# A change to a kernel

A Trainium2 kernel in raw Bass. Each change is traced through the code before it is run; then its result is given, and at the end why.

## The inputs

From the reference program:

~~~python
D_MODEL = 1024
BATCH = 1
SEQ = 2048
DEPTH = 1
HEAD_DIM = 64
ATTN_GROUPS = ((128, 1), (512, 4), (2048, 16))
N_ATTN_GROUPS = len(ATTN_GROUPS)
HEADS_PER_GROUP = 8
N_ATTN_HEADS = N_ATTN_GROUPS * HEADS_PER_GROUP
ATTN_OUT_WIDTH = HEADS_PER_GROUP * HEAD_DIM
QKV_WIDTH = 3 * N_ATTN_HEADS * HEAD_DIM
BLOCK = 128
REL_BUCKETS = 32
REL_MAX_DIST = 2048
SSM_WIDTH = D_MODEL // 2
SSM_GROUP = 16
SSM_GROUPS = SSM_WIDTH // SSM_GROUP
SSM_STATE = 64
IN_WIDTH = QKV_WIDTH + SSM_WIDTH + 2 * D_MODEL
N_EXPERTS = 32
TOP_K = 4
D_FF = D_MODEL
SWIGLU_LIMIT = 7.0
SWIGLU_ALPHA = 1.702
EPS = 1e-6
kernel_name = "hybrid_dilated_attn_s5_moe_block"
~~~

The reference program's inputs, by name, type and shape:

~~~text
x: float32 [1, 2048, 1024]
g_mix: float32 [1, 1024]
w_in: float32 [1, 1024, 7168]
q_gain: float32 [1, 3, 64]
k_gain: float32 [1, 3, 64]
rel_bias: float32 [32, 24]
ssm_a_re: float32 [1, 32, 64]
ssm_a_im: float32 [1, 32, 64]
ssm_log_dt: float32 [1, 32]
ssm_b_re: float32 [1, 32, 64, 16]
ssm_b_im: float32 [1, 32, 64, 16]
ssm_c_re: float32 [1, 32, 16, 64]
ssm_c_im: float32 [1, 32, 16, 64]
ssm_d: float32 [1, 512]
w_glu: float32 [1, 512, 512]
b_glu: float32 [1, 512]
w_attn_proj: float32 [1, 512, 1024]
w_ssm_proj: float32 [1, 512, 1024]
w_out: float32 [1, 1024, 1024]
g_ffn: float32 [1, 1024]
w_router: float32 [1, 1024, 32]
b_router: float32 [1, 32]
w_gate_up: float32 [1, 32, 1024, 2048]
b_gate_up: float32 [1, 32, 2048]
w_down: float32 [1, 32, 1024, 1024]
b_down: float32 [1, 32, 1024]
~~~

## The kernel

This version passes the check below. Parts that the changes do not touch are left out, as marked.

~~~python
# ... lines 1 to 3 stand in the diff
from concourse import mybir
ALU = mybir.AluOpType
ACT = mybir.ActivationFunctionType
AX = mybir.AxisListType
F32 = mybir.dt.float32
F32R = mybir.dt.float32r
I32 = mybir.dt.int32
U32 = mybir.dt.uint32
ds = bass.ds
P = 128
D = 1024
KD = D // P
S = 2048
NT = S // P
DH = 64
GROUPS = ((128, 1), (512, 4), (2048, 16))
HG = 8
AW = HG * DH
NFT = AW // P
QKV = 3 * len(GROUPS) * AW
EPS = 1e-6
CH = 512
NCH = S // CH
NBLK = CH // P
MASKED = 1e30
BUCKETS, MAX_DIST = 32, 2048
STEPS_W = 384
RW = DH + 2
SW = 512
SG, SC, SN = 32, 16, 64
PAIRS = SG // 2
TS = 16
NC = S // TS
NE = 32
TOPK = 4
FF = 1024
# ... lines 40 to 46 stand in the diff
SLOTS = NE * REGION + LARGE
DUMP = S + LARGE
# ... lines 49 to 54 stand in the diff
        self.nc, self.ctx, self.tag, self.taken, self.cleared = nc, ctx, tag, [], []
        ctx.callback(self.give_back)
    def sb(self, name, shape, dt=F32):
        return self.ctx.enter_context(self.nc.sbuf_tensor(f"{self.tag}_{name}", list(shape), dt))
    def ps(self, name, shape=(P, 512), dt=F32):
        return self.ctx.enter_context(self.nc.psum_tensor(f"{self.tag}_{name}", list(shape), dt))
    def sem(self, name):
        self.taken.append(self.nc.alloc_semaphore(f"{self.tag}_{name}"))
        return self.taken[-1]
    def give_back(self):
        for sem in self.cleared:
            self.nc.release_semaphore(sem)
        Tools.used = Tools.used + self.taken
    def clear_used(self, pool):
        for sem in Tools.used:
            pool.sem_clear(sem)
        self.cleared, Tools.used = Tools.used, []
    def sems(self, names):
        return [self.sem(n) for n in names.split()]
class Steps:
    def __init__(self, eng, sem, base=0):
        self.eng, self.sem, self.base, self.n = eng, sem, base, 0
    def __call__(self, ins):
        self.n += 1
        ins.then_inc(self.sem, 1)
        self.eng.wait_ge(self.sem, self.base + self.n)
def stop_until(eng, sem, value, tick):
    eng.wait_ge(sem, value)
    eng.sem_inc(tick, 1)
def on_rows(row, n):
    return row.rearrange("(a w) -> a w", a=1).to_broadcast([n, row.shape[0]])
def make_constants(nc, ident, upper, ones):
    with ExitStack() as ctx:
        t_ = Tools(nc, ctx, "cst")
# ... lines 89 to 101 left out
def project(nc, x, g_row, w_in, ident, ssm, rel_bias, onehot, prm, rho, s5_d, rows_d, rep_d, u_d, qkv_d, gate_d,
# ... lines 103 to 112 left out
    NG = len(GROUPS)
# ... lines 114 to 124 left out
    with ExitStack() as ctx:
# ... lines 126 to 144 left out
        (g_in, ss_ready, ms_ready, rms_ready, rstd_ready, h_ready, turned, hh_ready, hl_ready, wh_ready, wl_ready,
         w_free, mm, o_ready, summed, sq_ready, hss_ready, hms_ready, hrms_ready, hrstd_ready) = t_.sems(
            "g_in ss_ready ms_ready rms_ready rstd_ready h_ready turned hh_ready hl_ready wh_ready wl_ready "
            "w_free mm o_ready summed sq_ready hss_ready hms_ready hrms_ready hrstd_ready")
# ... lines 149 to 157 left out
        def place(t, at, *shape):
            n = int(np.prod(shape))
            v = t[:, at:at + n]
# ... lines 161 to 170 left out
        hot = [t[0:BUCKETS + 1, at:at + STEPS_W] for t, at in ((xt[0], 128), (xt[1], 0), (xt[1], 512))]
        rows = [t[0:HG, at:at + STEPS_W] for t, at in ((xt[2], 0), (xt[2], 512), (gb, 0))]
# ... lines 173 to 187 left out
        before = [sum(k == Q for k in kinds[:n]) for n in range(len(kinds) + 1)]
# ... lines 189 to 193 left out
        with nc.Block() as block:
            @block.gpsimd
            def _(pool):
                t_.clear_used(pool)
                go = Steps(pool, step_p)
                pool.wait_ge(turned, 2 * NT)
# ... lines 200 to 234 left out
            def _(sp):
# ... lines 236 to 242 left out
                def load_x(b):
                    if b >= XR:
                        sp.wait_ge(turned, 2 * (b - XR) + 2)
# ... lines 246 to 258 left out
                def load_maps():
                    sp.wait_ge(turned, 2 * NT)
# ... lines 261 to 345 left out
            def _(pe):
                def turn(b):
                    pe.wait_ge(h_ready, b + 1)
                    for h in range(2):
# ... lines 350 to 354 left out
                        last.then_inc(turned, 1)
# ... lines 356 to 415 left out
            def _(act):
                act.dma_start(gb[:, :], on_rows(g_row, P)).then_inc(g_in, 16)
# ... lines 418 to 429 left out
                def high(b):
                    for h in range(2):
                        act.wait_ge(turned, 2 * b + h + 1)
# ... lines 433 to 444 left out
                def leave(n):
# ... lines 446 to 454 left out
                    else:
# ... lines 456 to 461 left out
                        act.activation(ot[n % OR][:, :], po[n % OB][:, :],
                                       ACT.Sigmoid if kind == GATE else ACT.Copy).then_inc(o_ready, 1)
# ... lines 464 to 473 left out
                for m in range(NM):
                    for t in range(NT):
# ... lines 476 to 487 left out
                        if (m, t) == (MAPS, 9):
                            act.wait_ge(decay_known, 1)
                            act.activation(rho[:, :], lre, ACT.Exp, scale=float(TS)).then_inc(rho_ready, 1)
                leave(NM * NT - 1)
            @block.vector
            def _(dve):
                tt, tsc, stt = dve.tensor_tensor, dve.tensor_scalar, dve.scalar_tensor_tensor
                def mean(b):
# ... lines 496 to 499 left out
                    tt(ms[:, z], ss[:, 2 * (b % 2):2 * (b % 2) + 1], ss[:, 2 * (b % 2) + 1:2 * (b % 2) + 2],
                       ALU.add).then_inc(summed, 1)
                    dve.wait_ge(summed, b + 1)
                    tsc(ms[:, z], ms[:, z], 1.0 / D, EPS, ALU.mult, ALU.add).then_inc(ms_ready, 1)
                def normalise(b):
# ... lines 505 to 508 left out
                    if b == 0:
                        dve.wait_ge(g_in, 16)
                    stt(xt[b % XR][:, :], xt[b % XR][:, :], rstd[:, z], gb[:, :], ALU.mult, ALU.mult).then_inc(h_ready, 1)
                def low(b):
                    for h in range(2):
                        part = (slice(None), slice(4 * h, 4 * h + 4), slice(b * P, (b + 1) * P))
                        dve.wait_ge(hh_ready, 2 * b + h + 1)
                        tt(hl[part], pt[h][:, :].rearrange("p (k n) -> p k n", k=4), hh[part].bitcast(F32),
# ... lines 517 to 555 left out
                def maps():
                    t4 = vv[8:12]
# ... lines 558 to 566 left out
                    for c in (C1, C2, C3):
                        go(stt(vv[1], vv[2], -c, vv[1], ALU.mult, ALU.add))
# ... lines 569 to 575 left out
                    for k in (5, 4, 3, 2):
                        cmul(vv[4], vv[5], vv[0], vv[1], vv[2], vv[3], t4)
                        tsc(vv[2], vv[4], 1 / k, 1.0, ALU.mult, ALU.add)
                        go(tsc(vv[3], vv[5], 1 / k, None, ALU.mult))
                    cmul(vv[4], vv[5], vv[0], vv[1], vv[2], vv[3], t4)
                    for _ in range(HALVINGS):
                        stt(t4[0], vv[4], 2.0, vv[4], ALU.add, ALU.mult)
                        tt(t4[1], vv[5], vv[5], ALU.mult)
                        go(stt(t4[2], vv[4], 1.0, vv[5], ALU.add, ALU.mult))
                        tt(vv[4], t4[0], t4[1], ALU.subtract)
                        go(tsc(vv[5], t4[2], 2.0, None, ALU.mult))
                    er, ei = vv[4][:, one], vv[5][:, one]
                    s4 = [t[:, one] for t in t4]
# ... lines 589 to 624 left out
                def table(b):
# ... lines 626 to 640 left out
                    dve.sem_inc(tab_ready, 1)
# ... lines 642 to 705 left out
def s5(nc, u_d, ident, rho, s5_d, y_out, loads):
# ... lines 707 to 712 left out
    with ExitStack() as ctx:
# ... lines 714 to 733 left out
        tab_in, map_in, cpad_in, f_in, y_stored = ([t_.sem(f"{n}{z}") for z in range(2)] for n in (
            "tab_in", "map_in", "cpad_in", "f_in", "y_stored"))
# ... lines 736 to 739 left out
        with nc.Block() as block:
            @block.sync
            def _(sp):
                tokens = u_d.rearrange("(p j) c -> p j c", j=TS)
                def load_tok(f):
                    parts = 2 if f == 0 else 1
                    for part in range(parts):
                        cols = slice(f * P + part * P // parts, f * P + (part + 1) * P // parts)
                        sp.dma_start(tok[:, :, cols], tokens[:, :, cols]).then_inc(half_in if part else tok_in[f], 16)
                def load_maps(b):
# ... lines 750 to 756 left out
                    sp.dma_start(tab[b % 2][:, :, :, :], tab_d[:, :, q, :]).then_inc(tab_in[b % 2], 16)
# ... lines 758 to 767 left out
                def store(b):
                    sp.wait_ge(o_saved, 4 * (b + 1))
                    sp.dma_start(y_out[:, b, :], yT[b % 2][:, :]).then_inc(y_stored[b % 2], 16)
# ... lines 771 to 790 left out
            def _(pool):
# ... lines 792 to 797 left out
                def order_half(h, loaded, done):
                    pool.wait_ge(loaded, 16)
                    pool.tensor_copy(ust[0][:, BP * h:BP * (h + 1), :, :],
                                     tok[:, :, h * P // 2:(h + 1) * P // 2].rearrange("p j (g c) -> p g j c", c=SC)).then_inc(done, 1)
# ... lines 802 to 917 left out
            def _(dve):
                tt, stt = dve.tensor_tensor, dve.scalar_tensor_tensor
                go = Steps(dve, step_v)
                def scan(b):
# ... lines 922 to 929 left out
                    dve.wait_ge(tab_in[z], 16 * (b // 2) + 16)
# ... lines 931 to 946 left out
                    for h in range(2):
                        rows = slice(SN * h, SN * (h + 1))
                        tt(st[z][rows, h, 0, :, 1:], rt[0][rows, :, 0:n], rt[1][rows, :, 0:n], ALU.subtract)
                        last = stt(st[z][rows, h, 1, :, 1:], rt[2][rows, :, 0:n], -1.0, rt[3][rows, :, 0:n], ALU.mult,
                                   ALU.subtract)
                    go(last)
                    dve.sem_inc(st_ready, 1)
# ... lines 954 to 969 left out
def bucket_onehot():
    hot = np.zeros((BUCKETS + 1, len(GROUPS), STEPS_W), np.float32)
    exact = BUCKETS // 2
    for g, (window, dilation) in enumerate(GROUPS):
        steps = 2 * P - 1 - np.arange(STEPS_W)
        inside = (steps >= 0) & (steps <= window // dilation)
        dist = np.clip(steps, 0, None) * dilation
# ... lines 977 to 985 left out
def attention(nc, qkv_d, gains, rep_d, ident, pieces, spare, early, rows0, y_src, att_d):
    NB, PR = 6, 3
    AO = 4
# ... lines 989 to 994 left out
    with ExitStack() as ctx:
        t_ = Tools(nc, ctx, "att")
        bias = [early[:, :].rearrange("p (h s) -> p h s", h=HG)]
        bias += [t_.sb(f"bias{g}", [P, HG, 2 * P]) for g in range(1, len(GROUPS))]
# ... lines 999 to 1023 left out
        with nc.Block() as block:
            @block.sync
            def _(sp):
# ... lines 1027 to 1032 left out
                def load_bias(g):
                    sp.dma_start(bias[g][:, :, :], shifted_bias(rep_d, g)).then_inc(bias_in[g], 16)
# ... lines 1035 to 1139 left out
            def _(act):
# ... lines 1141 to 1146 left out
                def probabilities(u):
                    n, j = divmod(u, PB)
                    off = first(n)
                    for e in range(2):
# ... lines 1151 to 1154 left out
                        act.activation(pp[u % 3][:, e, off:], sc[u % 3][:, e, off:], ACT.Exp, bias=ao[n % AO][:, h, DH:DH + 1],
                                       scale=-1.0, accum_out=ao[n % AO][:, h, DH + 1:DH + 2]).then_inc(p_ready, 1)
# ... lines 1157 to 1170 left out
            def _(dve):
# ... lines 1172 to 1179 left out
                def add_bias(u):
# ... lines 1181 to 1189 left out
                    for e in range(2):
                        h = 2 * j + e
                        dve.tensor_tensor_reduce(sc[u % 3][:, e, off:], sb[u % 3][:, e, off:],
                                                 bias[blocks[n][0]][:, h, off:], 1.0, MASKED, ALU.add, ALU.min,
# ... lines 1194 to 1209 left out
def mix(nc, ident, yT_d, att_d, gate_d, weights, b_glu, w_out, spare, early, rows0, x_rows, mixed_d):
    KA = AW // P
    NO = D // P
    NG = len(GROUPS)
    COMBINE_AT, TURN_AT, SPLIT_AT = ((2, 3, 4, 5), (0, 1, 3, 4)), ((3, 4, 5, 6), (1, 3, 4, 5)), (1, 0)
    GLU_AT = {2: (0, 1), 4: (2, 3)}
    GATED_AT, LOAD_AT = (3, 5), ((2, 3, 4, 5), (1, 2, 4, 5))
    GR, MR, OB = 3, 3, 4
    with ExitStack() as ctx:
# ... lines 1219 to 1225 left out
        sg = [spare[:, z * CH:(z + 1) * CH] for z in range(2)]
# ... lines 1227 to 1230 left out
        low, den, rden = ([spare[:, at + z * HG:at + (z + 1) * HG] for z in range(2)]
                          for at in (2 * CH + 2 * HG * n for n in range(3)))
        dif, wgt, part = ([spare[:, at + z * NG * HG:at + (z + 1) * NG * HG].rearrange("p (g h) -> p g h", g=NG)
                           for z in range(2)] for at in (2 * CH + 6 * HG + 2 * NG * HG * n for n in range(3)))
        comb, (m1, m2) = ([spare[:, at + n * AW:at + (n + 1) * AW] for n in range(2)] for at in (c_at, m_at))
# ... lines 1236 to 1241 left out
        (bg_in, y_in, yh_ready, yl_ready, glu_mm, sig, gated, y2h_ready, y2l_ready, step, added,
         dif_ready, w_ready, combined, turned, ah_ready, al_ready, mm, weighed_a, weighed_b, mx_ready, wo_in) = t_.sems(
            "bg_in y_in yh_ready yl_ready glu_mm sig gated y2h_ready y2l_ready step added "
            "dif_ready w_ready combined turned ah_ready al_ready mm weighed_a weighed_b mx_ready wo_in")
        with nc.Block() as block:
            @block.sync
            def _(sp):
# ... lines 1249 to 1278 left out
                for c in range(NCH):
                    for o in range(NO):
                        t = c * NO + o
                        at = LOAD_AT[c > 0]
                        if c + 1 < NCH and o in at and NBLK * (c + 1) + at.index(o) + 2 < NT:
                            load_att(NBLK * (c + 1) + at.index(o) + 2)
# ... lines 1285 to 1288 left out
                        if c == NCH - 1 and o < 4:
                            if o == 0:
                                sp.wait_ge(y2l_ready, KA * NCH)
                                sp.wait_ge(turned, NT)
# ... lines 1293 to 1305 left out
            def _(pe):
                def turn(n):
# ... lines 1308 to 1312 left out
                    last.then_inc(turned, 1)
                def glu(c, parts):
                    z = c % 2
                    for f in parts:
                        if KA * c + f >= 2:
                            pe.wait_ge(sig, KA * c + f - 1)
# ... lines 1319 to 1358 left out
            def _(act):
# ... lines 1360 to 1366 left out
                def sigmoid(c, f):
# ... lines 1368 to 1370 left out
                    act.activation(sg[f % 2][:, :], pg[f % 2][:, :], ACT.Sigmoid, bias=bg[:, f:f + 1]).then_inc(sig, 1)
# ... lines 1372 to 1381 left out
                def save(n):
                    act.wait_ge(turned, n + 1)
# ... lines 1384 to 1429 left out
            def _(dve):
# ... lines 1431 to 1435 left out
                def gate(c, f):
                    dve.wait_ge(sig, KA * c + f + 1)
                    tt(y[:, f, :], y[:, f, :], sg[f % 2][:, :], ALU.mult).then_inc(gated, 1)
# ... lines 1439 to 1453 left out
                def combine(n):
                    z = n % 2
                    dve.wait_ge(w_ready, n + 1)
                    for g in range(NG):
                        last = tt(part[z][:, g, :], wgt[z][:, g, :], a[z][g][:, :, DH + 1], ALU.mult)
                    chain(last)
                    chain(tt(den[z][:, :], part[z][:, 0, :], part[z][:, 1, :], ALU.add))
                    chain(tt(den[z][:, :], den[z][:, :], part[z][:, 2, :], ALU.add))
                    chain(dve.reciprocal(rden[z][:, :], den[z][:, :]))
                    chain(tt(part[z][:, :, :], wgt[z][:, :, :], rden[z][:, :].unsqueeze(1).to_broadcast([P, NG, HG]),
                             ALU.mult))
                    def weighted(dst, g):
                        return tt(dst[:, :].rearrange("p (h d) -> p h d", h=HG), a[z][g][:, :, 0:DH],
                                  part[z][:, g, :].unsqueeze(2).to_broadcast([P, HG, DH]), ALU.mult)
                    weighted(m1, 0)
                    weighted(m2, 1)
                    if n >= 2:
                        dve.wait_ge(turned, n - 1)
# ... lines 1472 to 1509 left out
                for c in range(NCH):
                    more = c + 1 < NCH
                    for o in range(NO):
                        n = NBLK * (c + 1)
                        at = COMBINE_AT[c > 0]
                        if more and o in at:
                            if at.index(o) == 0 or at[at.index(o) - 1] != GATED_AT[0]:
                                compare(n + at.index(o))
                            combine(n + at.index(o))
                        if more and o == SPLIT_AT[c > 0]:
                            split_y(c + 1)
                        if more and o == GATED_AT[0]:
                            compare(n + at.index(o) + 1)
# ... lines 1523 to 1539 left out
def route(nc, x, mixed_d, w, early, g_row, w_router, b_router, ident, upper, ones, acc_d, h2_d, slots_d,
          table_d):
    with ExitStack() as ctx:
# ... lines 1543 to 1565 left out
        both, upto, before, above = (t_.sb(n, [P, NK, NE]) for n in ("both", "upto", "before", "above"))
        row, ei, nth, kind, own, later, whole, at, pair = (t_.sb(n, [P, 1]) for n in (
            "row", "ei", "nth", "kind", "own", "later", "whole", "at", "pair"))
# ... lines 1569 to 1578 left out
        (wh_ready, wl_ready, mh_ready, ml_ready, c_in, iot, mm, x1_ready, step, ms_ready, rms_ready, h2_ready, turned, h2T_ready, lg_mm, ex_in,
         ex_ready, mask_ready, rank_mm, rank_read, pay_ready, pay_free, sc_out, cnt_mm, fin, tab_out) = t_.sems(
            "wh_ready wl_ready mh_ready ml_ready c_in iot mm x1_ready step ms_ready rms_ready h2_ready turned h2T_ready lg_mm ex_in "
            "ex_ready mask_ready rank_mm rank_read pay_ready pay_free sc_out cnt_mm fin tab_out")
        rows = lambda ap, t: ap[ds(t * P, P), :]
        with nc.Block() as block:
# ... lines 1585 to 1600 left out
            def _(act):
                act.sem_inc(h2T_ready, 2)
                for z in range(2):
                    act.sem_inc(x1_out[z], 16)
                    act.sem_inc(h2_out[z], 16)
# ... lines 1606 to 1611 left out
                def save(t):
                    for h in range(2):
                        act.wait_ge(turned, 2 * t + h + 3)
# ... lines 1615 to 1618 left out
                def gates(t):
                    act.wait_ge(ex_in, t + 2)
                    act.activation(ex[:, :], v8[:, 0:TOPK], ACT.Exp, bias=nbest[:, :],
# ... lines 1622 to 1656 left out
            def _(pe):
                pe.sem_inc(lg_mm, 1)
                pe.sem_inc(turned, 2)
# ... lines 1660 to 1672 left out
                def turn(t, z):
                    pe.wait_ge(h2_ready, t + 3)
                    for h in range(2):
# ... lines 1676 to 1680 left out
                        last.then_inc(turned, 1)
                def logits(t, part=range(KD)):
                    if part[0] == 0:
                        pe.wait_ge(h2T_ready, 2 * t + 4)
                        pe.wait_ge(ex_in, t + 1)
                    for k in part:
                        pe.matmul(pl[:, 0:NE], h2T[:, k, :], wr[:, k, :], start=(k == 0), stop=False)
                    if part[-1] == KD - 1:
# ... lines 1689 to 1718 left out
            def _(pool):
                pool.sem_inc(pay_free, 2)
# ... lines 1721 to 1729 left out
                with pool.Fori(0, NT // 2) as i:
                    for z in range(2):
# ... lines 1732 to 1737 left out
                        pool.sem_inc(pay_free, 1)
            @block.vector
            def _(dve):
                tt, tsc, stt = dve.tensor_tensor, dve.tensor_scalar, dve.scalar_tensor_tensor
                dve.sem_inc(x1_ready, 4)
                dve.sem_inc(h2_ready, 2)
                dve.sem_inc(ex_in, 1)
                dve.memset(chosen[:, :], 0.0)
                FRONT, PER = 2, 13
                def normalise(t, z, i, chain, first=False):
# ... lines 1748 to 1761 left out
                    dve.wait_ge(turned, 2 * t + 2)
                    stt(h2[z][:, :], x1[z][:, :], rstd[:, :], gb[:, :], ALU.mult, ALU.mult).then_inc(h2_ready, 1)
# ... lines 1764 to 1766 left out
                def choose(t, z, chain, more=False):
                    dve.wait_ge(lg_mm, t + 2)
                    chain(dve.tensor_copy(lg[:, :], pl[:, 0:NE]))
                    dve.sem_inc(tick, 1)
                    chain(dve.max(v8[:, :], lg[:, :]))
                    dve.sem_inc(tick, 1)
# ... lines 1773 to 1789 left out
                    chain(stt(slot[:, :], idx[:, :], float(REGION), rsel[:, :], ALU.mult, ALU.add))
# ... lines 1791 to 1825 left out
                for j in range(1, REGION // LARGE):
                    chain(stt(full[:, :], cnt[:, :], 2.0 * HALF + j * LARGE, full[:, :], ALU.is_gt, ALU.add))
                chain(stt(rest[:, :], full[:, :], -float(LARGE), cnt[:, :], ALU.mult, ALU.add))
                chain(tsc(two[:, :], rest[:, :], float(LARGE), None, ALU.is_gt))
                chain(stt(over[:, :], rest[:, :], -float(HALF), two[:, :], ALU.add, ALU.mult))
# ... lines 1831 to 1847 left out
                chain(stt(own[:, :], kind[:, :], -float(NE), ei[:, :], ALU.mult, ALU.add))
# ... lines 1849 to 1853 left out
                chain(stt(at[:, :], nth[:, :], 1.0, pair[:, :], ALU.subtract, ALU.mult))
                tsc(tab_i[:, TW - 1:TW].bitcast(F32), at[:, :], float(LARGE - HALF), float(LARGE), ALU.mult, ALU.add)
# ... lines 1856 to 1860 left out
                chain(tt(full[:, :], full[:, :], rest[:, :], ALU.mult))
                chain(dve.tensor_reduce(at[:, :], full[:, :], AX.X, ALU.add))
                chain(tt(nth[:, :], nth[:, :], at[:, :], ALU.add))
                chain(stt(tab[:, 1:2], own[:, :], float(REGION), nth[:, :], ALU.mult, ALU.add))
                chain(tsc(tab[:, 1:2], tab[:, 1:2], float(NE * REGION), None, ALU.min))
                tsc(tab[:, 0:1], own[:, :], float(NE - 1), None, ALU.min)
                chain(dve.tensor_tensor_scan(tab[:, 2:2 + NK], junk[:, 0:NK], end[:, :], 1.0, ALU.mult, ALU.max))
                chain(tt(tab[:, 2:2 + NK], tab[:, 2:2 + NK], ecol[:, 0:NK], ALU.add))
                dve.tensor_copy(tab_i[:, 0:2 + NK], tab[:, 0:2 + NK]).then_inc(fin, 1)
def experts(nc, ident, w_gu, b_gu, w_down, b_down, h2_d, acc_d, slots_d, table_d):
    RAW = 4
    G3 = LARGE // P
    B6 = 2 * G3
    with ExitStack() as ctx:
        t_ = Tools(nc, ctx, "ex")
        tab = t_.sb("tab", [1, TILES * TW], I32)
        wg = [t_.sb(f"wg{r}", [P, KD, 2, P]) for r in range(RAW)]
        wd = [t_.sb(f"wd{r}", [P, D]) for r in range(RAW)]
        wgh, wgl = ([t_.sb(f"{n}{z}", [P, KD, 2, P], F32R) for z in range(2)] for n in ("wgh", "wgl"))
        wdh, wdl = ([t_.sb(f"{n}{z}", [P, D], F32R) for z in range(2)] for n in ("wdh", "wdl"))
        nxt, cur = (t_.sb(n, [P, G3, 2], I32) for n in ("nxt", "cur"))
        lim = t_.sb("lim", [P, 1], I32)
        pos, inside = (t_.sb(n, [P, G3]) for n in ("pos", "inside"))
        xg = t_.sb("xg", [P, G3, D])
        xs = t_.sb("x", [P, 2, KD, LARGE], F32R)
        xh, xl = xs[:, 0, :, :], xs[:, 1, :, :]
        bin_, bgu = (t_.sb(n, [P, 2 * NF]) for n in ("bin", "bgu"))
        bd = t_.sb("bd", [P, D])
        t1, sg, t2, t4, at = ([t_.sb(f"{n}{z}", [P, LARGE]) for z in range(2)] for n in ("t1", "sg", "t2", "t4", "at"))
        ath, atl = ([t_.sb(f"{n}{z}", [P, LARGE], F32R) for z in range(2)] for n in ("ath", "atl"))
        part = [t_.sb(f"part{j}", [P, HALF]) for j in range(2)]
        y = t_.sb("y", [P, G3, D])
        down = [t_.ps(f"d{n}") for n in range(B6)]
# ... lines 1894 to 1904 stand in the diff
            eng.wait_ge(tab_in, 16)
            return [eng.value_load(tab[0:1, 2 + k:3 + k], min_val=1 + k, max_val=2 * NE) for k in range(len(SIZES))]
        def flat(w):
            return w if len(w.shape) == 2 else w.rearrange("p k j n -> p (k j n)")
        def counts_for(b, nb):
            return 1 if b < nb - 1 else 1 + B6 - nb
        def two_halves(size):
# ... lines 1912 to 1919 stand in the diff
                def expert(i):
                    return sp.value_load(tab[0:1, ds(i * TW, 1)], min_val=0, max_val=NE - 1)
                def weights(e, f):
                    r = f % RAW
                    sp.dma_start(wg[r][:, :, :, :], w_gu[ds(e, 1), f].rearrange("o p k j n -> (o p) k j n")).then_inc(
                        wg_in[r], 16)
                    sp.dma_start(wd[r][:, :], w_down[ds(e, 1), f * P:(f + 1) * P, :].rearrange("o p n -> (o p) n")).then_inc(
                        wd_in[r], 16)
                def biases(e):
                    sp.dma_start(bin_[:, :], b_gu[ds(e, 1)].rearrange("o p n -> (o p) n")).then_inc(b_in, 16)
                sp.dma_start(tab[:, :], table_d.rearrange("a b -> (a b)").rearrange("(o n) -> o n", o=1)).then_inc(tab_in, 16)
                sp.wait_ge(tab_in, 16)
                base = sp.value_load(tab[0:1, 1:2], min_val=0, max_val=NE * REGION)
                sp.dma_start(nxt[:, :, :], slots_d[ds(base, LARGE), :].rearrange("(g p) w -> p g w", p=P)).then_inc(sl0_in, 16)
                e = expert(0)
                weights(e, 0)
                biases(e)
                n = numbers(sp)[-1]
                sp.wait_ge(g_in, 16 * G3)
                for f in range(1, RAW):
                    weights(e, f)
                with sp.Fori(0, n) as i:
                    e = expert(i)
                    for f in range(NF - RAW):
                        sp.wait_ge(wgl_ready, NF * i + f + 1)
                        sp.wait_ge(wdl_ready, NF * i + f + 1)
                        weights(e, f + RAW)
                    sp.wait_ge(y_ready, B6 * i + B6)
                    sp.dma_start(bd[:, :], b_down[ds(e, 1), :].to_broadcast([P, D])).then_inc(bd_in, 16)
                    e = expert(i + 1)
                    sp.wait_ge(b_ready, i + 1)
                    biases(e)
                    for f in range(RAW):
                        sp.wait_ge(wgl_ready, NF * i + NF - RAW + f + 1)
                        sp.wait_ge(wdl_ready, NF * i + NF - RAW + f + 1)
# ... lines 1955 to 1958 left out
                stop_until(sp, b_in, n * 16 + 16, tick)
            @block.gpsimd
            def _(pool):
                pool.sem_inc(y_free, 1)
# ... lines 1963 to 1966 left out
                def fetch(i, ng, first=False):
                    if first:
                        pool.wait_ge(sl0_in, 16)
                    else:
                        base = pool.value_load(tab[0:1, ds(i * TW + 1, 1)], min_val=0, max_val=NE * REGION)
                        pool.dma_start(nxt[:, :, :], slots_d[ds(base, LARGE), :].rearrange("(g p) w -> p g w", p=P)).then_inc(
                            sl_in, 16)
                        limit(i)
                        stop_until(pool, sl_in, 16 * i, tick)
                        stop_until(pool, turned, B6 * i, tick)
                    for g in range(ng):
                        pool.indirect_dma_start(
                            out=xg[:, g, :], out_offset=None, in_=h2_d,
                            in_offset=bass.IndirectOffsetOnAxis(ap=nxt[:, g, 0:1].bitcast(U32), axis=0)).then_inc(
                                g_in, 16 if g < ng - 1 else 16 * (1 + G3 - ng))
                def tile(i, ng):
                    stop_until(pool, g_in, 16 * G3 * i + 16 * G3, tick)
# ... lines 1984 to 1987 left out
                    pool.tensor_tensor(cur[:, :, 1].bitcast(F32), nxt[:, :, 1].bitcast(F32), inside[:, :],
                                       ALU.mult).then_inc(cur_ready, 1)
                    stop_until(pool, cur_ready, i + 1, tick)
                    fetch(i + 1, ng)
                    for g in range(ng):
                        stop_until(pool, y_scaled, G3 * i + g + 1, tick)
                        pool.indirect_dma_start(
                            out=acc_d, out_offset=bass.IndirectOffsetOnAxis(ap=cur[:, g, 0:1].bitcast(U32), axis=0),
                            in_=y[:, g, :], in_offset=None, compute_op=ALU.add).then_inc(
                                y_out, 16 if g < ng - 1 else 16 * (1 + G3 - ng))
                    pool.wait_ge(y_out, 16 * G3 * i + 16 * G3)
                    pool.sem_inc(y_free, 1)
                pool.wait_ge(pos_ready, 1)
                fetch(0, G3, True)
                limit(0)
                ends = numbers(pool)
                t_.clear_used(pool)
                for k, size in enumerate(SIZES):
                    with pool.Fori(ends[k - 1] if k else 0, ends[k]) as i:
                        tile(i, -(-size // P))
                pool.wait_ge(g_in, ends[-1] * (16 * G3) + 16 * G3)
                pool.wait_ge(lim_in, ends[-1] * 16 + 16)
            @block.tensor
            def _(pe):
                pe.sem_inc(down_mm, 1)
                ends = numbers(pe)
                def turn(i, b, nb):
                    g, h = divmod(b, 2)
                    if b >= 2:
                        pe.wait_ge(xl_ready, B6 * i + b - 1)
                    for k in range(4):
                        last = pe.transpose(gu[b % 2][:, k * P:(k + 1) * P],
                                            xg[:, g, (4 * h + k) * P:(4 * h + k + 1) * P], ident[:, :])
                    last.then_inc(turned, counts_for(b, nb))
                def gate_up(i, f, size):
                    pe.wait_ge(wgl_ready, NF * i + f + 1)
                    if f == 0:
                        pe.wait_ge(xl_ready, B6 * i + B6)
# ... lines 2026 to 2032 stand in the diff
                                          xs[:, :, k, 0:size], start=(k == 0), stop=False)
                            else:
                                for x in (xh, xl):
                                    pe.matmul(gu[j][:, 0:size], h[:, k, j, :], x[:, k, 0:size],
                                              start=(k == 0 and x is xh), stop=False)
                            last = pe.matmul(gu[j][:, 0:size], l[:, k, j, :], xh[:, k, 0:size], start=False,
                                             stop=(k == KD - 1))
                        last.then_inc(gu_mm, 1)
                def down_product(i, f, g, ng, size):
                    if g == 0:
                        pe.wait_ge(wdl_ready, NF * i + f + 1)
                        pe.wait_ge(act_ready, 2 * NF * i + 2 * f + 2)
                        if f == 0:
                            pe.wait_ge(y_ready, B6 * i + B6)
                    z = f % 2
                    for h in range(2):
                        if stacked(g, size):
                            for m, w in ((P, wdh), (P // 2, wdl)) if f == 0 else ((P // 2, wdl), (P, wdh)):
                                last = pe.matmul(down[2 * g + h][0:m, :], ath[z][:, g * P:g * P + m],
                                                 w[z][:, h * 512:(h + 1) * 512], start=(f == 0 and m == P),
                                                 stop=(f == NF - 1 and m == P))
                            continue
                        for a, w in ((ath, wdh), (ath, wdl), (atl, wdh)):
                            last = pe.matmul(down[2 * g + h][:, :], a[z][:, g * P:(g + 1) * P],
                                             w[z][:, h * 512:(h + 1) * 512], start=(f == 0 and a is ath and w is wdh),
                                             stop=(f == NF - 1 and a is atl))
                    if g == ng - 1:
                        last.then_inc(down_mm, 1)
                def tile(i, size):
                    ng = -(-size // P)
                    gate_up(i, 0, size)
                    for f in range(1, NF):
                        gate_up(i, f, size)
# ... lines 2066 to 2071 stand in the diff
                        turn(i + 1, 2 * g + 1, 2 * ng)
                        down_product(i, NF - 1, g, ng, size)
                pe.wait_ge(g_in, 16 * G3)
                for b in range(B6):
                    turn(0, b, B6)
                for k, size in enumerate(SIZES):
                    with pe.Fori(ends[k - 1] if k else 0, ends[k]) as i:
                        tile(i, size)
            @block.scalar
            def _(act):
                ends = numbers(act)
                def split_gate_up(i, f, free=None):
                    if free is not None:
                        act.wait_ge(gu_mm, free)
                    act.wait_ge(wg_in[f % RAW], 16 * (NF // RAW) * i + 16 * (f // RAW) + 16)
                    act.activation(flat(wgh[f % 2][:, :, :, :]), flat(wg[f % RAW][:, :, :, :]), ACT.Copy).then_inc(
                        wgh_ready, 1)
                def split_down(i, f, free=None):
                    if free is not None:
                        act.wait_ge(down_mm, free)
                    act.wait_ge(wd_in[f % RAW], 16 * (NF // RAW) * i + 16 * (f // RAW) + 16)
                    act.activation(wdh[f % 2][:, :], wd[f % RAW][:, :], ACT.Copy).then_inc(wdh_ready, 1)
                def save_x(i, nb):
                    for b in range(nb):
                        g, h = divmod(b, 2)
                        act.wait_ge(turned, B6 * i + b + 1)
                        act.activation(xh[:, 4 * h:4 * h + 4, g * P:(g + 1) * P],
                                       gu[b % 2][:, :].rearrange("p (k n) -> p k n", k=4),
                                       ACT.Copy).then_inc(xh_ready, counts_for(b, nb))
                def scale(i, ng):
                    act.wait_ge(cur_ready, i + 1)
                    for g in range(ng):
                        act.wait_ge(y_ready, B6 * i + B6 + (2 * g + 2 if g < ng - 1 else B6))
                        act.activation(y[:, g, :], y[:, g, :], ACT.Copy, scale=cur[:, g, 1:2].bitcast(F32)).then_inc(
                            y_scaled, 1 if g < ng - 1 else 1 + G3 - ng)
                def tile(i, size):
                    def upper_half(f, j):
                        if two_halves(size):
                            act.wait_ge(gu_mm, 2 * NF * i + 2 * f + j + 1)
                            act.activation(part[j][:, 0:size], gu[j][:, size:2 * size], ACT.Identity,
                                           bias=bgu[:, NF * j + f:NF * j + f + 1]).then_inc(part_ready, 1)
                        else:
                            act.sem_inc(part_ready, 1)
# ... lines 2115 to 2122 stand in the diff
                        di, nf = divmod(f + 2, NF)
                        split_gate_up(i + di, nf, 2 * NF * i + 2 * f + 2)
                        di, nf = divmod(f + 1, NF)
                        split_down(i + di, nf, NF * i + f + 1)
                    scale(i, -(-size // P))
                split_gate_up(0, 0)
                save_x(0, B6)
                split_down(0, 0)
                split_gate_up(0, 1)
                for k, size in enumerate(SIZES):
                    with act.Fori(ends[k - 1] if k else 0, ends[k]) as i:
                        tile(i, size)
            @block.vector
            def _(dve):
                tt, tsc, stt = dve.tensor_tensor, dve.tensor_scalar, dve.scalar_tensor_tensor
                dve.sem_inc(y_ready, B6)
                ends = numbers(dve)
                def split_gate_up(s, z, r):
                    dve.wait_ge(wgh_ready, s + 1)
                    tt(flat(wgl[z][:, :, :, :]), flat(wg[r][:, :, :, :]), flat(wgh[z][:, :, :, :]).bitcast(F32),
                       ALU.subtract).then_inc(wgl_ready, 1)
                def split_down(s, z, r):
                    dve.wait_ge(wdh_ready, s + 1)
                    tt(wdl[z][:, :], wd[r][:, :], wdh[z][:, :].bitcast(F32), ALU.subtract).then_inc(wdl_ready, 1)
                def save_x(i, nb):
                    for b in range(nb):
                        g, h = divmod(b, 2)
                        part = (slice(None), slice(4 * h, 4 * h + 4), slice(g * P, (g + 1) * P))
                        dve.wait_ge(xh_ready, B6 * i + b + 1)
                        tt(xl[part], gu[b % 2][:, :].rearrange("p (k n) -> p k n", k=4), xh[part].bitcast(F32),
                           ALU.subtract).then_inc(xl_ready, counts_for(b, nb))
                def tile(i, size):
# ... lines 2155 to 2191 stand in the diff
                        if stacked(nb // 2 - 1, size):
                            for a, b, t, c in ((0, tail, atl, 0), (tail, size, ath, P // 2)):
                                tt(t[z][:, a + c:b + c], at[z][:, a:b], ath[z][:, a:b].bitcast(F32),
                                   ALU.subtract).then_inc(act_ready, 1)
                        else:
                            tt(atl[z][:, w], at[z][:, w], ath[z][:, w].bitcast(F32), ALU.subtract).then_inc(act_ready, 2)
                        if f == NF - 1:
# ... lines 2199 to 2205 stand in the diff
                    dve.wait_ge(y_free, i + 1)
                    dve.wait_ge(down_mm, NF * i + NF + 1)
                    for b in range(nb):
                        g, h = divmod(b, 2)
                        cols = slice(h * 512, (h + 1) * 512)
                        if stacked(g, size):
                            tt(y[0:P // 2, g, cols], down[b][0:P // 2, :], bd[0:P // 2, cols], ALU.add).then_inc(lower, 1)
                        else:
                            tt(y[:, g, cols], down[b][:, :], bd[:, cols], ALU.add).then_inc(y_ready, counts_for(b, nb))
                    if stacked(nb // 2 - 1, size):
                        for b in range(nb - 2, nb):
                            g, h = divmod(b, 2)
                            cols = slice(h * 512, (h + 1) * 512)
                            dve.wait_ge(lower, 2 * i + h + 1)
                            tt(y[0:P // 2, g, cols], down[b][P // 2:P, :], y[0:P // 2, g, cols],
                               ALU.add).then_inc(y_ready, counts_for(b, nb))
                    else:
                        dve.sem_inc(lower, 2)
                split_gate_up(0, 0, 0)
                save_x(0, B6)
                split_gate_up(1, 1, 1)
                for k, size in enumerate(SIZES):
                    with dve.Fori(ends[k - 1] if k else 0, ends[k]) as i:
                        tile(i, size)
def hybrid_layer(nc, a, acc_d):
    Tools.used = []
    scratch = lambda name, shape, dt=F32: nc.dram_tensor(name, list(shape), dt, kind="Internal").ap()
    u_d = scratch("u_d", [S, SW])
    qkv_d = scratch("qkv_d", [len(GROUPS), S, 3, AW])
    gate_d = scratch("gate_d", [P, 2 * KD, S])
    att_d = scratch("att_d", [len(GROUPS), S, HG * RW])
    yT_d = scratch("yT_d", [P, SW // P, S])
    mixed_d = scratch("mixed_d", [P, KD, S])
# ... lines 2239 to 2290 left out
def kernel(x, g_mix, w_in, q_gain, k_gain, rel_bias, ssm_a_re, ssm_a_im, ssm_log_dt, ssm_b_re, ssm_b_im, ssm_c_re,
           ssm_c_im, ssm_d, w_glu, b_glu, w_attn_proj, w_ssm_proj, w_out, g_ffn, w_router, b_router, w_gate_up,
           b_gate_up, w_down, b_down):
    import concourse.bacc as bacc
    from concourse.bass_utils import run_bass_kernel_spmd
# ... lines 2296 to 2324 left out
~~~

## The check

Each version is built for the chip and then run in the instruction-level simulator with its race detector on. The run must end, and the outputs must be finite and agree with the reference within bounds. A version can fail by a data race, a semaphore race, a deadlock, NaN or inf, wrong values, a read of memory that it has not written, or a refusal by the build. The simulator fills memory that was never written with NaN and refuses most reads of bytes that still belong to an earlier tile. The race detector takes semaphore waits and drains, with what follows from them, as order. Queue order serves between TensorE's matmuls and transposes, except in the row-tile case below; on another engine it does not order a compute instruction's write after an earlier compute instruction's read, whatever the distance. It also counts as data races, when nothing orders them, two engines on one PSUM bank and 32-partition quadrant, reads included; two matmuls from different row tiles of one tiling mode into one bank and quadrant; and two Pool instructions in which different Q7 cores both read or both write the same 16 partitions, the cores being counted from each operand's start partition. A wait on an engine's compute instruction covers its earlier compute instructions. Most reads of SBUF or PSUM bytes last written under another tensor's name are refused, padding included.

## Change 1, to the kernel above

~~~diff
--- before.py
+++ after.py
@@ -1,3 +1,4 @@
+import math
 from contextlib import ExitStack
 import numpy as np
 import concourse.bass as bass
@@ -40,7 +41,6 @@
 NF = FF // P
 SIZES = (384, 336, 320, 304, 288, 272, 256, 240, 224, 208, 192, 176, 160)
 LARGE, HALF = SIZES[0], 256
-POOL_SPLIT = 0
 NK = len(SIZES)
 NGT = LARGE // P
 REGION = -(-S // LARGE) * LARGE
@@ -49,6 +49,7 @@
 TW = 3 + NK
 TILES = 2 * NE + 2
 LIMIT, ALPHA = 7.0, 1.702
+GATE_LIMIT = LIMIT / (1.0 + math.exp(-ALPHA * LIMIT))
 class Tools:
     used = []
     def __init__(self, nc, ctx, tag):
@@ -1894,11 +1895,11 @@
         gu = [t_.ps(f"g{j}") for j in range(2)]
         wg_in = [t_.sem(f"wg_in{r}") for r in range(RAW)]
         wd_in = [t_.sem(f"wd_in{r}") for r in range(RAW)]
-        (tab_in, sl0_in, b_in, bd_in, wgh_ready, wgl_ready, wdh_ready, wdl_ready, gu_mm, down_mm, gu_read, act_ready, clip, sig,
-         part_ready, summed, lower, prod, at_step, turned, xh_ready, xl_ready, sl_in, g_in, cur_ready, b_ready, y_ready, y_scaled, y_out,
+        (tab_in, sl0_in, b_in, bd_in, wgh_ready, wgl_ready, wdh_ready, wdl_ready, gu_mm, down_mm, gu_read, act_ready, gate_read, sig,
+         part_ready, lower, prod, at_step, turned, xh_ready, xl_ready, sl_in, g_in, cur_ready, b_ready, y_ready, y_scaled, y_out,
          y_free, pos_ready, lim_in, inside_ready) = t_.sems(
-            "tab_in sl0_in b_in bd_in wgh_ready wgl_ready wdh_ready wdl_ready gu_mm down_mm gu_read act_ready clip sig "
-            "part_ready summed lower prod at_step turned xh_ready xl_ready sl_in g_in cur_ready b_ready y_ready y_scaled y_out "
+            "tab_in sl0_in b_in bd_in wgh_ready wgl_ready wdh_ready wdl_ready gu_mm down_mm gu_read act_ready gate_read sig "
+            "part_ready lower prod at_step turned xh_ready xl_ready sl_in g_in cur_ready b_ready y_ready y_scaled y_out "
             "y_free pos_ready lim_in inside_ready")
         tick = t_.sem("tick")
         def numbers(eng):
@@ -1912,8 +1913,6 @@
             return 2 * size <= 512
         def stacked(g, size):
             return size - g * P <= P // 2
-        def on_pool(size):
-            return size <= POOL_SPLIT
         with nc.Block() as block:
             @block.sync
             def _(sp):
@@ -2026,7 +2025,7 @@
                     h, l = wgh[f % 2], wgl[f % 2]
                     for j in range(2):
                         if f:
-                            pe.wait_ge((clip, gu_read)[j], NF * i + f)
+                            pe.wait_ge((gate_read, gu_read)[j], NF * i + f)
                         for k in range(KD):
                             if two_halves(size):
                                 pe.matmul(gu[j][:, 0:2 * size].rearrange("p (r n) -> p r n", r=2), h[:, k, j, :],
@@ -2066,6 +2065,7 @@
                         for g in range(ng):
                             down_product(i, f - 1, g, ng, size)
                     pe.wait_ge(g_in, 16 * G3 * i + 32 * G3)
+                    pe.wait_ge(gate_read, NF * i + NF)
                     pe.wait_ge(gu_read, NF * i + NF)
                     for g in range(ng):
                         turn(i + 1, 2 * g, 2 * ng)
@@ -2115,8 +2115,14 @@
                     act.wait_ge(b_ready, i + 1)
                     for f in range(NF):
                         upper_half(f, 0)
-                        act.wait_ge(clip, NF * i + f + 1)
-                        act.activation(sg[f % 2][:, 0:size], t1[f % 2][:, 0:size], ACT.Sigmoid, scale=ALPHA).then_inc(sig, 1)
+                        if two_halves(size):
+                            act.wait_ge(gate_read, NF * i + f + 1)
+                            act.activation(sg[f % 2][:, 0:size], t1[f % 2][:, 0:size], ACT.Gelu_apprx_sigmoid).then_inc(sig, 1)
+                        else:
+                            act.wait_ge(gu_mm, 2 * NF * i + 2 * f + 1)
+                            act.activation(sg[f % 2][:, 0:size], gu[0][:, 0:size], ACT.Gelu_apprx_sigmoid,
+                                           bias=bgu[:, f:f + 1]).then_inc(sig, 1)
+                            act.sem_inc(gate_read, 1)
                         upper_half(f, 1)
                         if f == NF - 1:
                             save_x(i + 1, 2 * -(-size // P))
@@ -2155,37 +2161,33 @@
                     nb = 2 * -(-size // P)
                     w, tail = slice(0, size), (nb // 2 - 1) * P
                     chain = Steps(dve, at_step, 2 * NF * i)
-                    def add_clip(f, j, t, bound, done):
-                        bias = bgu[:, NF * j + f:NF * j + f + 1]
+                    def add_halves(f, j, t, done):
                         dve.wait_ge(gu_mm, 2 * NF * i + 2 * f + j + 1)
-                        if two_halves(size):
-                            dve.wait_ge(part_ready, 2 * NF * i + 2 * f + j + 1)
-                            tt(t, gu[j][:, w], part[j][:, w], ALU.add).then_inc(summed, 1)
-                            dve.wait_ge(summed, 2 * NF * i + 2 * f + j + 1)
-                            tsc(t, t, bound, None, ALU.min).then_inc(done, 1)
-                        else:
-                            dve.sem_inc(summed, 1)
-                            tsc(t, gu[j][:, w], bias, bound, ALU.add, ALU.min).then_inc(done, 1)
+                        dve.wait_ge(part_ready, 2 * NF * i + 2 * f + j + 1)
+                        tt(t, gu[j][:, w], part[j][:, w], ALU.add).then_inc(done, 1)
                     dve.wait_ge(b_in, 16 * i + 16)
                     dve.tensor_copy(bgu[:, 0:NF], bin_[:, 0:NF])
                     tsc(bgu[:, NF:], bin_[:, NF:], 1.0, None, ALU.add).then_inc(b_ready, 1)
                     dve.wait_ge(b_ready, i + 1)
                     for f in range(NF):
                         z = f % 2
-                        add_clip(f, 0, t1[z][:, w], LIMIT, clip)
                         if two_halves(size):
-                            dve.wait_ge(sig, NF * i + f + 1)
-                            tt(t4[z][:, w], t1[z][:, w], sg[z][:, w], ALU.mult).then_inc(prod, 1)
-                        add_clip(f, 1, t2[z][:, w], LIMIT + 1.0, gu_read)
-                        if f == 0 and not on_pool(size):
+                            add_halves(f, 0, t1[z][:, w], gate_read)
+                            add_halves(f, 1, t2[z][:, w], gu_read)
+                        else:
+                            dve.wait_ge(gu_mm, 2 * NF * i + 2 * f + 2)
+                            tsc(t2[z][:, w], gu[1][:, w], bgu[:, NF + f:NF + f + 1], LIMIT + 1.0, ALU.add,
+                                ALU.min).then_inc(gu_read, 1)
+                        if f == 0:
                             split_down(NF * i, 0, 0)
+                        dve.wait_ge(gu_read, NF * i + f + 1)
                         if two_halves(size):
-                            dve.wait_ge(gu_read, NF * i + f + 1)
+                            tsc(t4[z][:, w], t2[z][:, w], LIMIT + 1.0, 1.0 - LIMIT, ALU.min, ALU.max).then_inc(prod, 1)
                         else:
-                            dve.wait_ge(sig, NF * i + f + 1)
-                            tt(t4[z][:, w], t1[z][:, w], sg[z][:, w], ALU.mult).then_inc(prod, 1)
+                            tsc(t4[z][:, w], t2[z][:, w], 1.0 - LIMIT, None, ALU.max).then_inc(prod, 1)
+                        dve.wait_ge(sig, NF * i + f + 1)
                         dve.wait_ge(prod, NF * i + f + 1)
-                        chain(stt(at[z][:, w], t2[z][:, w], 1.0 - LIMIT, t4[z][:, w], ALU.max, ALU.mult))
+                        chain(stt(at[z][:, w], sg[z][:, w], GATE_LIMIT, t4[z][:, w], ALU.min, ALU.mult))
                         if f:
                             dve.wait_ge(down_mm, NF * i + f)
                         chain(dve.tensor_copy(ath[z][:, w], at[z][:, w]))
@@ -2199,7 +2201,7 @@
                             save_x(i + 1, nb)
                             add_bias(i, nb, size)
                         split_gate_up(NF * i + f + 2, z, (f + 2) % RAW)
-                        if f < NF - 1 and not on_pool(size):
+                        if f < NF - 1:
                             split_down(NF * i + f + 1, 1 - z, (f + 1) % RAW)
                 def add_bias(i, nb, size):
                     dve.wait_ge(bd_in, 16 * i + 16)
~~~

### Trace

1. The hunks, in order.
   - `import math` is added. `POOL_SPLIT` and `on_pool` go. `GATE_LIMIT = LIMIT / (1 + exp(-ALPHA*LIMIT))` is added.
   - Semaphores: `clip` becomes `gate_read`, and `summed` goes.
   - PE: the wait before `gu[0]` moves from `clip` to `gate_read`, and a `gate_read` wait is added before the next tile's transposes.
   - ACT: `Sigmoid` on `t1` becomes `Gelu_apprx_sigmoid`, on `t1` for small tiles and directly on PSUM `gu[0]` for sizes above 256. The large path then runs `act.sem_inc(gate_read, 1)`.
   - DVE: `add_clip` becomes `add_halves` for small tiles and a single `tsc` on `gu[1]` for large ones. `t4` now holds the clipped up value, and the `stt` takes `sg` and `t4`.
   - DVE: the `on_pool` guards on `split_down` go.

2. Names. `POOL_SPLIT` was 0, so `on_pool(size)` was false for every size from 160 to 384, and dropping it changes nothing. The unpacking and the string both swap `clip` for `gate_read` and drop `summed` at the same places. The printed users of `clip` and `summed` are all replaced. The names agree.

3. Arithmetic. Before, the gate was min(g,7)·sigmoid(1.702·min(g,7)). Now it is min(g·sigmoid(1.702g), `GATE_LIMIT`), and `GATE_LIMIT` is 7·sigmoid(11.914). For positive g the function rises, so at g = 8 the min gives the value at 7. For g below 7 the function stays below the limit, and negative g gives a small negative value that the min leaves alone. The up side is clip(up+1, -6, 8), in both size branches. The formula is the same. The Trainium skill's ScalarE page names a gelu_apprx_sigmoid set, and bias and PSUM inputs are legal for an ACTIVATE.

4. Bias. `bgu[:, 0:NF]` is copied raw. ACT waits `b_ready >= i+1` before its first use. DVE rewrites `bgu` in tile i+1 only after waiting `sig >= NF*i+8`, which the f = 7 activation increments on completion. In small tiles the `part_ready` waits cover the `Identity` reads. No stale or overwritten bias is found.

5. Can `sg[z]` be overwritten at f while DVE still reads it for f-2? ACT waits `gu_mm >= 2*NF*i+2f+1`. PE's matmuls for f waited `wgl_ready >= NF*i+f+1`. That increment comes from `split_gate_up(NF*i+f, ...)` in DVE trip f-2, after the chained wait on `stt`. At f = 3, count 4 comes from trip 1, past the read of `sg[1]`. This closes. `t1[z]` is rewritten after DVE waited `sig` for f-2. `t2` and `t4` are covered by the `prod` and `chain` waits.

6. Small tile, f = 0. ACT copies the upper half of `gu[0]` to `part[0]`, giving `part_ready` 1. DVE waits for it, adds, and `gate_read` becomes 1 on completion. ACT runs the gelu from `t1`, then takes the upper half of `gu[1]`. DVE's second add waits `part_ready` 2. There is no cycle. PE at f = 1 waits `gate_read >= 1`, attached to the DVE instruction that read `gu[0]`, and ACT's read lies behind it. This path is ordered.

7. Two engines increment `gate_read`: ACT in large tiles, DVE in small ones. At the switch to tile i+1, DVE's first increment waits `gu_mm >= 2*NF*(i+1)+1`. PE reaches those matmuls only after its tile-end wait `gate_read >= NF*i+NF`, which needs all eight ACT increments. The counts do not mix, so no semaphore race comes from the shared name.

8. Large tile, size 384, i = 0. ACT at f = 0 waits `gu_mm >= 1`, then issues `act.activation(sg[0], gu[0], ...).then_inc(sig, 1)` and next `act.sem_inc(gate_read, 1)`. Nothing stands between them. Does `gate_read = 1` mean that the PSUM read has ended? The activation carries `sig`, not `gate_read`. The Trainium skill's PSUM page says semaphore operations are sequencer-only, and that the sequencer waits only for earlier engine instructions to be dispatched. It says an increment on a trailing sequencer instruction is no completion signal. So `gate_read` can become 1 while ACT still reads bank `gu[0]`.

9. Does another wait close it? PE's `gate_up(0, 1, 384)` waits `wgl_ready >= 2`. That count comes from the DVE prologue call `split_gate_up(1, 1, 1)`, which precedes the gelu. Then it waits `gate_read >= 1` and writes `gu[0][:, 0:384]` with `start=True`. The `gu_read` wait comes only before j = 1, and DVE increments it after reading `gu[1]`, before its `sig` wait. `down_product(0, 0)`, which waits `act_ready`, is issued after `gate_up(1)`.
   For a middle trip f = 4, `wgl_ready >= 5` comes from DVE trip 2, after `sig` for trip 2. It does not cover ACT's trip 3 read. Nothing else orders the two.

10. Tile end: PE waits `gate_read >= 8` and `gu_read >= 8`, then `turn(1, 0, 6)` writes `gu[0]`. Down products through f = 6 cover `sig` 7 only, so the f = 7 read of `gu[0]` has the same gap.

11. Comparison with other bare increments. `st_ready` follows `go(last)`, which waits. `y_free` follows a wait on `y_out`, and `stop_until` waits first. `act.sem_inc(part_ready, 1)` in large tiles guards no read. The new increment is the one printed here that guards a preceding unfinished access.

12. Other banks: ACT on `gu[0]` beside DVE on `gu[1]` are separate tensors, one bank each. No deadlock shows: each engine's waits in large tiles are met by PE or by earlier ACT work.

13. Weighing: values, counts and liveness hold. The exposed access is the ACT read of `gu[0]` against the next matmul into that bank in every large tile that runs. The forecast is a data race, with doubt only over whether the detector treats a bare increment as covering earlier engine work.

Verdict before the run: it fails with a data race (chance of passing: 27 in 100).

### Result

The version failed with a data race.

~~~text
PsumBankConflict: PSUM bank conflict (core 0): PE WRITE(ex_g0) and the earlier Activation READ(ex_g0) both use PSUM bank 6, partitions 0-31, and nothing orders them: the earlier instruction is Activation instruction #1294 and engine PE is only synchronized with Activation instructions through #1293.
Prior Instruction I-30808 : ACT Activation wait:S[ex_gu_mm]>=R[Activation_tmp_30805] out=[dt.float32@ex_sg0_set:[[384, 128], [1, 384]]] in=[dt.float32@ex_g0_set:[[512, 128], [1, 384]], dt.float32@ex_bgu_set:[[16, 128], [1, 1]], 1, 0] func=ActivationFunctionType.Gelu_apprx_sigmoid  update:S[ex_sig]++1
Current Instruction I-23559 :  PE Matmult wait:S[ex_gate_read]>=R[PE_tmp_23499] out=[dt.float32@ex_g0_set:[[512, 128], [1, 384]]] in=[dt.float32r@ex_x_set:[[6144, 128], [1, 384]], dt.float32r@ex_wgh1_set:[[2048, 128], [1, 128]]] start_tensor_calc=True stop_tensor_calc=False tile_size=(128, 128) tile_position=(0, 0) 
~~~

## Trying a fix

Step 8 of the trace found this fault. The `ex_g0` read is Activation #1294, which updates only `ex_sig`; the PE matmul waits `ex_gate_read`, whose bare increment reaches only #1293. ACT must wait for that read's `sig` count before it increments `gate_read`.

~~~diff
--- before.py
+++ after.py
@@ -2123,4 +2123,5 @@
                             act.activation(sg[f % 2][:, 0:size], gu[0][:, 0:size], ACT.Gelu_apprx_sigmoid,
                                            bias=bgu[:, f:f + 1]).then_inc(sig, 1)
+                            act.wait_ge(sig, NF * i + f + 1)
                             act.sem_inc(gate_read, 1)
                         upper_half(f, 1)
~~~

`sig` rises once per `f` in both size branches, so the new count `NF * i + f + 1` is exactly the gelu just issued. ACT waits on its own earlier instruction, so no cycle arises, and `gate_read` keeps its totals. Both PE waits, before the next matmuls and before the transposes, then cover the read. The remaining risk is a second race or a value error that the first stop hid; none is seen in the printed lines. Chance of passing: 88 in 100.

The patched version passed the check.

The run confirms that the wait closes the race between the gelu's read and PE; the patched version was not run on a chip. It cures the fault. "ACT must wait" is too strong: PE could wait on `sig` itself. The price is that ACT stops at each large trip until its gelu has ended, before it issues its next work. The cover before the transposes was not tested alone. No other printed place needs mending.

## Why change 1 failed

The deciding rule is in the Trainium skill's PSUM page: a bare semaphore operation follows the dispatch of earlier engine instructions, not their completion. In the large tiles the older code put `clip` on the DVE instruction that read `gu[0]`, so PE's wait covered the read.

A chip is exposed too: the same page gives `PSUM_COLLISION` and wrong read data for such an overlap. PE's 24 matmuls into `gu[1]` lie between, so an overlap may be rare; not run.

The trace in hindsight. The forecast was right, and by the real cause. Step 8 decided it, and step 9 showed that neither `wgl_ready` nor `gu_read` fills the gap; its counts hold (2 from the prologue, 5 from trip 2). Step 10 named the same gap before the transposes; in the patched version ACT's wait on `sig` stands before the increment that PE counts there, though the message shows only the matmul pair. Step 11's survey of bare increments rests partly on left-out lines: what precedes `dve.sem_inc(tab_ready, 1)` and `pool.sem_inc(pay_free, 1)` is not printed. One side reason in step 12 is false: in large tiles waits are also met by other engines, as PE's `gu_read` waits and ACT's `b_ready` wait are met by DVE. The finding of no deadlock stands, as the patched version ran to its end. The result settles the doubt in step 13: the checker does not count a bare `sem_inc` as covering the engine instruction before it.

To carry over. When a change moves a read to another engine, check that a semaphore the next writer waits on is attached to the reading instruction or to a later engine instruction of the same engine, or is raised after a wait that covers the read or after a drain. A bare `sem_inc` issued after the read, with no such wait or drain between, does not cover it.
